# A change to a kernel

A Trainium2 kernel in raw Bass for eight cores. Each change is traced through the code before it is run; then its result is given, and at the end why.

## The inputs

From the reference program:

~~~python
D_MODEL = 1024
BATCH = 16
SEQ = 4096
DEPTH = 2
MOBA_HEADS = 8
MOBA_HEAD_DIM = D_MODEL // 16
MOBA_WIDTH = MOBA_HEADS * MOBA_HEAD_DIM
MOBA_BLOCK = 256
MOBA_TOP_BLOCKS = 3
MOBA_QUERY_BLOCK = 128
ROPE_THETA = 500000.0
ROPE_DIM = MOBA_HEAD_DIM // 4
GLA_HEADS = 4
GLA_KEY_DIM = D_MODEL // 8
GLA_VAL_DIM = D_MODEL // 8
GLA_K_WIDTH = GLA_HEADS * GLA_KEY_DIM
GLA_V_WIDTH = GLA_HEADS * GLA_VAL_DIM
GLA_GATE_RANK = 16
GLA_GATE_TAU = 16.0
GLA_CHUNK = 64
N_BRANCHES = 2
IN_SPLITS = (MOBA_WIDTH, MOBA_WIDTH, MOBA_WIDTH, GLA_K_WIDTH, GLA_K_WIDTH, GLA_V_WIDTH, GLA_V_WIDTH, GLA_GATE_RANK, D_MODEL, D_MODEL)
IN_COLS = 3 * MOBA_WIDTH + 2 * GLA_K_WIDTH + 2 * GLA_V_WIDTH + GLA_GATE_RANK + N_BRANCHES * D_MODEL
FFN_DIM = 7 * D_MODEL // 2
N_EXPERTS = 8
TOP_K = 2
EXPERT_DIM = 7 * D_MODEL // 2
MOE_TOKEN_BLOCK = 1024
N_DENSE_LAYERS = (DEPTH + 1) // 2
N_MOE_LAYERS = DEPTH // 2
DEEPNORM_ALPHA = (2 * DEPTH) ** 0.25
DEEPNORM_BETA = (8 * DEPTH) ** -0.25
def setup_inputs(seed: int = 0) -> dict:
    key = jax.random.key(seed)
    ks = jax.random.split(key, 20)
    def nrm(k, shape, scale):
        return jax.random.normal(k, shape, jnp.float32) * scale
    return {
        "x": nrm(ks[0], (BATCH, SEQ, D_MODEL), 1.0),
        "w_in": nrm(ks[1], (DEPTH, D_MODEL, IN_COLS), D_MODEL ** -0.5),
        "w_gla_gate_up": nrm(ks[2], (DEPTH, GLA_GATE_RANK, GLA_K_WIDTH), GLA_GATE_RANK ** -0.5),
        "b_gla_gate": nrm(ks[3], (DEPTH, GLA_K_WIDTH), 0.1),
        "gla_norm_g": 1.0 + nrm(ks[4], (DEPTH, GLA_V_WIDTH), 0.02),
        "w_branch_a": nrm(ks[5], (DEPTH, MOBA_WIDTH, D_MODEL), MOBA_WIDTH ** -0.5 * DEEPNORM_BETA),
        "w_branch_b": nrm(ks[6], (DEPTH, GLA_V_WIDTH, D_MODEL), GLA_V_WIDTH ** -0.5 * DEEPNORM_BETA),
        "w_out": nrm(ks[7], (DEPTH, D_MODEL, D_MODEL), D_MODEL ** -0.5 * DEEPNORM_BETA),
        "ln_mix_g": 1.0 + nrm(ks[8], (DEPTH, D_MODEL), 0.02),
        "ln_mix_b": nrm(ks[9], (DEPTH, D_MODEL), 0.02),
        "ffn_w_gate": nrm(ks[10], (N_DENSE_LAYERS, D_MODEL, FFN_DIM), D_MODEL ** -0.5),
        "ffn_w_up": nrm(ks[11], (N_DENSE_LAYERS, D_MODEL, FFN_DIM), D_MODEL ** -0.5),
        "ffn_w_down": nrm(ks[12], (N_DENSE_LAYERS, FFN_DIM, D_MODEL), FFN_DIM ** -0.5 * DEEPNORM_BETA),
        "moe_w_router": nrm(ks[13], (N_MOE_LAYERS, D_MODEL, N_EXPERTS), D_MODEL ** -0.5),
        "moe_w_gate": nrm(ks[14], (N_MOE_LAYERS, N_EXPERTS, D_MODEL, EXPERT_DIM), D_MODEL ** -0.5),
        "moe_w_up": nrm(ks[15], (N_MOE_LAYERS, N_EXPERTS, D_MODEL, EXPERT_DIM), D_MODEL ** -0.5),
        "moe_w_down": nrm(ks[16], (N_MOE_LAYERS, N_EXPERTS, EXPERT_DIM, D_MODEL), EXPERT_DIM ** -0.5 * DEEPNORM_BETA),
        "ln_ffn_g": 1.0 + nrm(ks[17], (DEPTH, D_MODEL), 0.02),
        "ln_ffn_b": nrm(ks[18], (DEPTH, D_MODEL), 0.02),
    }
~~~

## The kernel

This version passes the check below. Parts that the changes do not touch are left out, as marked.

~~~python
import math
from contextlib import ExitStack
import numpy as np
import concourse.bass as bass
import concourse.mybir as mybir
from concourse.bass_utils import run_bass_kernel_spmd
F32 = mybir.dt.float32
BF16 = mybir.dt.bfloat16
I32 = mybir.dt.int32
AF = mybir.ActivationFunctionType
ALU = mybir.AluOpType
AX = mybir.AxisListType
D = 1024
DEPTH = 2
# ... lines 15 to 17 left out
FF = 3584
NE = 8
IN_COLS = 5648
ALPHA = (2 * DEPTH) ** 0.25
LN_EPS = 1e-5
G = 512
NEG = -240000.0
BIG = 1.0e30
# ... lines 26 to 46 left out
        self.eng = eng
# ... lines 48 to 53 left out
        self.stream = None
        self.dval = 0
class Sched:
# ... lines 57 to 59 left out
        self.ops = {e: [] for e in ENGS}
# ... lines 61 to 64 left out
    def res(self, name):
        r = Res(name)
        self.all_res.append(r)
        return r
    def _newsem(self, name):
        self.nsem += 1
        return self.stack.enter_context(self.nc.semaphore(f"{name[:40]}_{self.nsem}"))
# ... lines 72 to 99 left out
    def op(self, eng, fn, reads=(), writes=()):
# ... lines 101 to 105 left out
        st = Stream(name)
        st.sem = self._newsem(name[:48])
        return st
    def dma(self, q, out, in_, reads=(), writes=(), sres=None, load=True, stream=None, fn=None):
        o = Op(q, fn if fn is not None else (lambda e: e.dma_start(out=out, in_=in_)))
        o.is_dma = True
        st = stream if stream is not None else (sres.stream_w if load else sres.stream_r)
        if stream is None and (st is None or st.count >= DMA_EPOCH or st.q != q):
            fl = self.free_streams[q]
            while fl and fl[-1].count >= DMA_EPOCH - 64:
                fl.pop()
            if fl:
                st = fl.pop()
            else:
                st = Stream(sres.name + ("_w" if load else "_r"))
                st.sem = self._newsem(st.name[:48])
                st.q = q
            self.live_streams.append(st)
            if load:
                sres.stream_w = st
            else:
                sres.stream_r = st
        st.count += 1
        o.stream = st
        o.dval = st.count * 16
        self._collect(o, reads, writes)
        self.ops[q].append(o)
        return o
# ... lines 134 to 142 left out
        for st in self.live_streams:
            self.free_streams[st.q].append(st)
        self.live_streams = []
    def emit(self, final_tokens=()):
        nc = self.nc
        esems = {}
        for e in ENGS:
            cnt = 0
            ep = 0
            for o in self.ops[e]:
# ... lines 153 to 160 left out
                if (e, ep) not in esems:
                    esems[(e, ep)] = self._newsem(f"s_{e}_{ep}")
        stats = {e: [0, 0] for e in ENGS}
        def run(e):
            def body(eng):
                known = {}
                for o in self.ops[e]:
                    need = {}
                    for t in o.deps:
                        if t.is_dma:
                            sem, val = t.stream.sem, t.dval
                        else:
                            sem, val = esems[(t.eng, t.epoch)], t.val
# ... lines 174 to 176 left out
                    for k, (sem, val) in need.items():
# ... lines 178 to 180 left out
                        eng.wait_ge(sem, val)
# ... lines 182 to 184 left out
                    if o.is_dma:
                        ins.then_inc(o.stream.sem, 16)
                    elif o.needs_inc:
                        ins.then_inc(esems[(e, o.epoch)], 1)
                if e == "pool":
                    for t in final_tokens:
                        eng.wait_ge(t.stream.sem, t.dval)
# ... lines 192 to 202 left out
def block_table():
    tab = {}
# ... lines 205 to 207 left out
        tab[key] = n
        n += 1
    for l in range(DEPTH):
        for name, _ in INP:
# ... lines 212 to 232 left out
    def __init__(self, S=4096, NSEQ=2, layers=(0, 1), do_mix=True, do_ffn=True, dbg=False, parts="AB", skip=()):
        self.S = S
        self.NSEQ = NSEQ
        self.T = S * NSEQ
# ... lines 237 to 243 left out
def build_program(cfg):
    S_, NSEQ, T = cfg.S, cfg.NSEQ, cfg.T
# ... lines 246 to 249 left out
    def din(name, shape, dt=F32):
        return nc.dram_tensor(name, list(shape), dt, kind="ExternalInput").ap()
# ... lines 252 to 263 left out
    f_d = din("ffn_w_down", [1, FF, D])
# ... lines 265 to 280 left out
    m_rT = din("moe_w_router_T", [NE, D])
    NTT = T // 128
    NGRP = (2 * T + NE * 511) // 512
# ... lines 284 to 289 left out
    tab, NBLKS = block_table()
    BASE_M = tab[("m", 0, "g", 0)]
    wsc_d = nc.dram_tensor("wsc", [BASE_M, 128, 4096], BF16, kind="Internal").ap()
    wsm = nc.dram_tensor("wsm", [NE * 21, 128, 4096], BF16, kind="Internal").ap()
# ... lines 294 to 296 left out
    wsc = _W()
    x1s = nc.dram_tensor("x1s", [T, D], F32, kind="Internal").ap()
    xs1 = nc.dram_tensor("xs1", [T, D], F32, kind="Internal").ap()
    yas = nc.dram_tensor("yas", [T // G, 128, 4, G], BF16, kind="Internal").ap()
    s2t = nc.dram_tensor("s2t", [NSLOT, 1], I32, kind="Internal").ap()
    ygs = nc.dram_tensor("ygs", [NSLOT, D], F32, kind="Internal").ap()
    y_out = nc.dram_tensor("y", [T, D], F32, kind="ExternalOutput").ap()
    dbg_t = {}
    if cfg.dbg:
        NGT = T // G
# ... lines 307 to 309 left out
    with ExitStack() as top:
        S = Sched(nc, top)
        r_wsc = [S.res(f"wsc{i}") for i in range(NBLKS)]
        r_x1s = [S.res(f"x1s{i}") for i in range(T // G)]
        r_xs1 = [S.res(f"xs1{i}") for i in range(T // G)]
        r_yas = [S.res(f"yas{i}") for i in range(T // G)]
        final_tokens = []
        r_dbg = S.res("dbg")
        pre = {"st": None, "ops": []}
        def pre_begin(name):
            pre["st"] = S.new_stream(name)
            pre["ops"] = []
        def pre_end():
            for o in pre["ops"]:
                o.dval = pre["st"].count * 16
        def conv(key, src, view):
            b = tab[key]
            if view == "c8":
                dst = wsc[b].rearrange("p (c n) -> p c n", c=8)
                s = src.rearrange("(c p) n -> p c n", p=128)
# ... lines 330 to 335 stand in the diff
            pre["ops"].append(S.dma("pool", dst, s, writes=[r_wsc[b]], sres=r_wsc[b], load=True, stream=pre["st"]))
        def prepass_layer(l):
            pre_begin(f"pre_l{l}a")
            for name, off in INP[:3]:
                conv((l, name), w_in[l][:, off:off + 512], "c8")
            pre_end()
            pre_begin(f"pre_l{l}")
            for name, off in INP[3:]:
                conv((l, name), w_in[l][:, off:off + 512], "c8")
            conv((l, "lg"), w_in[l][:, LG_OFF:LG_OFF + 16], "lg")
            conv((l, "wa"), w_ba[l], "c4")
            conv((l, "wb"), w_bb[l], "c4")
            conv((l, "wo0"), w_o[l][:, 0:512], "c8")
            conv((l, "wo1"), w_o[l][:, 512:1024], "c8")
            pre_end()
        def prepass_ffn():
            pre_begin("pre_ffn")
# ... lines 353 to 359 stand in the diff
                pre_begin(f"pre_moe{e}")
                for i in range(7):
                    conv(("m", e, "g", i), m_g[0][e][:, i * 512:(i + 1) * 512], "c8")
                    conv(("m", e, "u", i), m_u[0][e][:, i * 512:(i + 1) * 512], "c8")
                    conv(("m", e, "d", i), m_d[0][e][i * 512:(i + 1) * 512, :], "c4")
                pre_end()
        sbn = {"n": 0}
        def sb(st, name, shape, dt):
            sbn["n"] += 1
            return st.enter_context(nc.sbuf_tensor(f"{name}_{sbn['n']}", list(shape), dt))
        psb = [top.enter_context(nc.psum_tensor(f"ps{i}", [128, 512], F32)) for i in range(8)]
        r_ps = [S.res(f"ps{i}") for i in range(8)]
        identb = sb(top, "identb", [128, 128], BF16)
        r_ident = S.res("ident")
        S.dma("pool", identb[:], c_ident, writes=[r_ident], sres=r_ident)
        lgR = sb(top, "lgR", [128, T // 128, NE], F32)
        r_lgR = S.res("lgR")
        identf = sb(top, "identf", [128, 128], F32)
        r_identf = S.res("identf")
        S.dma("pool", identf[:], c_ident, writes=[r_identf], sres=r_identf)
        wring = []
        r_wring = []
        wstate = {"i": 0}
        def set_ring(st, n):
            wring[:] = [sb(st, f"wring{i}", [128, 4096], BF16) for i in range(n)]
            r_wring[:] = [S.res(f"wring{i}") for i in range(n)]
            wstate["i"] = 0
        def wload(key, view):
            i = wstate["i"] % len(wring)
            wstate["i"] += 1
            b = tab[key]
            if view == "lg":
                S.dma("sp", wring[i][:, 0:128], wsc[b][:, 0:128], reads=[r_wsc[b]], writes=[r_wring[i]], sres=r_wring[i])
            else:
                S.dma("sp", wring[i][:], wsc[b], reads=[r_wsc[b]], writes=[r_wring[i]], sres=r_wring[i])
            t = wring[i]
            if view == "c8":
                v = t[:].rearrange("p (c n) -> p c n", c=8)
            elif view == "c4":
                v = t[:].rearrange("p (c n) -> p c n", c=4)
            else:
                v = t[:, 0:128].rearrange("p (c n) -> p c n", c=8)
            return v, r_wring[i]
        def MM(out, lhsT, rhs, start, stop, R, W, **kw):
            S.op("pe", lambda e: e.matmul(out, lhsT=lhsT, rhs=rhs, start=start, stop=stop, **kw), reads=R, writes=W)
        def TR(out, in_, ident, R, W):
            S.op("pe", lambda e: e.transpose(out=out, in_=in_, identity=ident), reads=R, writes=W)
        def ACT(out, in_, func, R, W, **kw):
            S.op("act", lambda e: e.activation(out=out, in_=in_, func=func, **kw), reads=R, writes=W)
        def V(eng, meth, R, W, **kw):
            S.op(eng, lambda e: getattr(e, meth)(**kw), reads=R, writes=W)
        def layer_norm_tile(st_tiles, tin, r_tin, gb, bb, r_gbl, out, r_out, eng="dve"):
            stt, r_st = st_tiles
            V("dve", "bn_stats", [r_tin], [r_st], out=stt[:, 0:6], in_=tin[:, 0:512])
            V("dve", "bn_stats", [r_tin], [r_st], out=stt[:, 6:12], in_=tin[:, 512:1024])
            V("dve", "bn_aggr", [r_st], [r_st], out=stt[:, 12:14], in_=stt[:, 0:12])
            V("dve", "tensor_scalar_add", [r_st], [r_st], out=stt[:, 13:14], in0=stt[:, 13:14], scalar1=LN_EPS)
            ACT(stt[:, 13:14], stt[:, 13:14], AF.Sqrt, [r_st], [r_st])
            V("dve", "reciprocal", [r_st], [r_st], out=stt[:, 13:14], in_=stt[:, 13:14])
            V("dve", "tensor_scalar", [r_tin, r_st], [r_tin], out=tin[:], in0=tin[:], scalar1=stt[:, 12:13],
# ... lines 420 to 425 stand in the diff
            pst = [3, 4]
            PACCS, PTR, PMISC = (2, 5), 6, 7
            def cload(st, name, shape, dt, src, q="pool"):
                t = sb(st, name, shape, dt)
                r = S.res(name)
                S.dma(q, t[:], src, writes=[r], sres=r)
                return t, r
            with ExitStack() as st:
              if "A" in cfg.parts:
                  set_ring(st, 4)
                  cc, r_cc = cload(st, "cc", [128, NTS, 16], F32, c_cc.rearrange("(t p) k -> p t k", p=128))
                  ss, r_ss = cload(st, "ss", [128, NTS, 16], F32, c_ss.rearrange("(t p) k -> p t k", p=128))
                  cmb, r_cmb = cload(st, "cmb", [128, 4, 512], BF16, c_cmb.rearrange("c p n -> p c n"))
                  oh, r_oh = cload(st, "oh", [16, S_], BF16, c_oh)
                  onesb = sb(st, "onesb", [128, 1], BF16)
                  r_ones = S.res("onesb")
                  V("pool", "memset", [], [r_ones], ap=onesb[:], constant=1.0)
                  zerob = sb(st, "zerob", [128, 512], BF16)
# ... lines 444 to 452 left out
                  NXB = 2
                  xf = [sb(st, f"xf{i}", [128, D], F32) for i in range(NXB)]
                  r_xf = [S.res(f"xf{i}") for i in range(NXB)]
                  xb = [sb(st, f"xb{i}", [128, D], BF16) for i in range(NXB)]
                  r_xb = [S.res(f"xb{i}") for i in range(NXB)]
                  xT = sb(st, "xT", [128, 8, G], BF16)
                  r_xT = S.res("xT")
# ... lines 460 to 489 left out
                  ring = {"big": 0, "st": 0, "pt": 0, "x": 0}
                  def nbig():
                      i = pbig[ring["big"] % len(pbig)]
                      ring["big"] += 1
                      return i
                  def prelude(s, g):
                      QTb, r_QTb, BTb, r_BTb = QTs[g % 2], r_QTs[g % 2], BTs[g % 2], r_BTs[g % 2]
                      tok0 = s * S_ + g * G
                      gi = tok0 // G
                      for t in range(4):
                          i = ring["x"] % NXB
                          ring["x"] += 1
                          r0 = tok0 + t * 128
                          S.dma("sp", xf[i][:], x_src[r0:r0 + 128, :], reads=[r_xsrc[gi]], writes=[r_xf[i]], sres=r_xf[i])
                          ACT(xb[i][:], xf[i][:], AF.Copy, [r_xf[i]], [r_xb[i]])
                          ptr = psb[PTR][:].bitcast(BF16).rearrange("p (c n) -> p c n", c=8)
# ... lines 506 to 573 left out
                      for t in range(4 if "gate" not in cfg.skip else 0):
# ... lines 575 to 577 left out
                          pg = psb[PMISC][:, 128:256]
# ... lines 579 to 610 left out
                  def attend(s, g, pre):
                      QTb, r_QTb, BTb, r_BTb = QTs[g % 2], r_QTs[g % 2], BTs[g % 2], r_BTs[g % 2]
                      tok0 = s * S_ + g * G
                      gi = tok0 // G
# ... lines 615 to 638 left out
                      def emit_pv(h, c):
                          gk = c // 4
                          a_i = h % 2
                          PACC = PACCS[a_i]
                          acc = psb[PACC][:, 0:260].rearrange("p (q d) -> p q d", q=4)
# ... lines 644 to 686 left out
            with ExitStack() as st:
              if "B" in cfg.parts:
# ... lines 689 to 706 left out
                  NXB = 2
                  xf = [sb(st, f"xf_B{i}", [128, D], F32) for i in range(NXB)]
                  r_xf = [S.res(f"xf{i}") for i in range(NXB)]
                  xb = [sb(st, f"xb_B{i}", [128, D], BF16) for i in range(NXB)]
                  r_xb = [S.res(f"xb{i}") for i in range(NXB)]
                  xT = sb(st, "xT_B", [128, 8, G], BF16)
                  r_xT = S.res("xT")
# ... lines 714 to 743 left out
                  sg = sb(st, "sg_B", [128, 2, G], F32)
# ... lines 745 to 747 left out
                  tin = [sb(st, f"tin_B{i}", [128, D], F32) for i in range(2)]
                  r_tin = [S.res(f"tin{i}") for i in range(2)]
                  x1o = [sb(st, f"x1o_B{i}", [128, D], F32) for i in range(2)]
                  r_x1o = [S.res(f"x1o{i}") for i in range(2)]
                  lst = sb(st, "lst_B", [128, 16], F32)
                  r_lst = S.res("lst")
# ... lines 754 to 758 left out
                  ring = {"big": 0, "x": 0, "ln": 0}
                  pbigB = [0, 1, 2, 4, 5]
                  def nbig():
                      i = pbigB[ring["big"] % len(pbigB)]
                      ring["big"] += 1
                      return i
                  for s in range(NSEQ):
                      V("pool", "memset", [], [r_stf[0]], ap=stf[:], constant=0.0)
                      V("pool", "memset", [], [r_stb[0]], ap=stb[:], constant=0.0)
                      for g in range(NG):
                          tok0 = s * S_ + g * G
                          gi = tok0 // G
                          for t in range(4):
                              i = ring["x"] % NXB
                              ring["x"] += 1
                              r0 = tok0 + t * 128
                              S.dma("pool", xf[i][:], x_src[r0:r0 + 128, :], reads=[r_xsrc[gi]], writes=[r_xf[i]], sres=r_xf[i])
                              ACT(xb[i][:], xf[i][:], AF.Copy, [r_xf[i]], [r_xb[i]])
                              ptr = psb[PTR][:].bitcast(BF16).rearrange("p (c n) -> p c n", c=8)
# ... lines 778 to 860 left out
                          for t in range(4):
# ... lines 862 to 871 left out
                              for h in range(GH):
                                  V("dve", "tensor_scalar", [r_ps[PO], r_hn], [r_ob], out=ob[:, h * 128:(h + 1) * 128],
                                    in0=po[:, h * 128:(h + 1) * 128], scalar1=hn[:, 24 + 2 * h:25 + 2 * h], scalar2=hn[:, 32 + h:33 + h],
                                    op0=ALU.subtract, op1=ALU.mult)
                              V("dve", "tensor_tensor", [r_ob, r_gnt], [r_ob], out=ob[:], in0=ob[:], in1=gnt[:], op=ALU.mult)
                              V("dve", "tensor_tensor", [r_ob, r_rgs[t]], [r_yb], out=yb[:], in0=ob[:], in1=rgs[:, t, :], op=ALU.mult)
                              for kc in range(4):
                                  TR(ptr4[:, kc, :], yb[:, kc * 128:(kc + 1) * 128], identb[:], [r_yb, r_ident], [r_ps[PTR]])
                              V("dve", "tensor_copy", [r_ps[PTR]], [r_ybT], out=ybT[:, :, t * 128:(t + 1) * 128], in_=ptr4[:, 0:4, :])
                          wa_v, rwa = wload((l, "wa"), "c4")
                          wb_v, rwb = wload((l, "wb"), "c4")
                          for half in range(2):
                              ga_v, rga = wload((l, f"ga{half}"), "c8")
                              gb_v, rgb = wload((l, f"gb{half}"), "c8")
                              for mm_ in range(4):
                                  m = half * 4 + mm_
                                  cs = slice(mm_ * 128, (mm_ + 1) * 128)
                                  ms = slice(m * 128, (m + 1) * 128)
                                  pi = nbig()
                                  for c in range(8):
                                      MM(psb[pi][:], ga_v[:, c, cs], xT[:, c, :], c == 0, c == 7, [r_xT, rga], [r_ps[pi]])
                                  ACT(sg[:, 0, :], psb[pi][:], AF.Sigmoid, [r_ps[pi]], [r_sg[0]])
                                  pi = nbig()
                                  for c in range(4):
                                      MM(psb[pi][:], wa_v[:, c, ms], yaT[:, c, :], c == 0, c == 3, [r_yaT, rwa], [r_ps[pi]])
                                  V("dve", "tensor_tensor", [r_ps[pi], r_sg[0]], [r_sg[0]], out=sg[:, 0, :], in0=psb[pi][:], in1=sg[:, 0, :], op=ALU.mult)
                                  pi = nbig()
                                  for c in range(8):
                                      MM(psb[pi][:], gb_v[:, c, cs], xT[:, c, :], c == 0, c == 7, [r_xT, rgb], [r_ps[pi]])
                                  ACT(sg[:, 1, :], psb[pi][:], AF.Sigmoid, [r_ps[pi]], [r_sg[1]])
                                  pi = nbig()
                                  for c in range(4):
                                      MM(psb[pi][:], wb_v[:, c, ms], ybT[:, c, :], c == 0, c == 3, [r_ybT, rwb], [r_ps[pi]])
                                  V("dve", "tensor_tensor", [r_ps[pi], r_sg[1]], [r_sg[1]], out=sg[:, 1, :], in0=psb[pi][:], in1=sg[:, 1, :], op=ALU.mult)
                                  V("dve", "tensor_tensor", [r_sg[0], r_sg[1]], [r_mT], out=mT[:, m, :], in0=sg[:, 0, :], in1=sg[:, 1, :], op=ALU.add)
                          if cfg.dbg:
                              final_tokens.append(S.dma("pool", dbg_t["ybT"][gi], ybT[:], reads=[r_ybT], writes=[r_dbg], sres=r_dbg))
                              final_tokens.append(S.dma("pool", dbg_t["mT"][gi], mT[:], reads=[r_mT], writes=[r_dbg], sres=r_dbg))
                          wo_v0, rwo0 = wload((l, "wo0"), "c8")
                          wo_v1, rwo1 = wload((l, "wo1"), "c8")
                          for t in range(4):
                              i = ring["ln"] % 2
                              ring["ln"] += 1
                              r0 = tok0 + t * 128
                              S.dma("pool", tin[i][:], x_src[r0:r0 + 128, :], reads=[r_xsrc[gi]], writes=[r_tin[i]], sres=r_tin[i])
                              for half, (wv_, rw_) in enumerate(((wo_v0, rwo0), (wo_v1, rwo1))):
                                  pi = nbig()
                                  for c in range(8):
                                      MM(psb[pi][:], mT[:, c, t * 128:(t + 1) * 128], wv_[:, c, :], c == 0, c == 7, [r_mT, rw_], [r_ps[pi]])
                                  hs = slice(half * 512, (half + 1) * 512)
                                  V("dve", "scalar_tensor_tensor", [r_ps[pi], r_tin[i]], [r_tin[i]], out=tin[i][:, hs], in0=tin[i][:, hs],
                                    scalar=ALPHA, in1=psb[pi][:], op0=ALU.mult, op1=ALU.add)
                              layer_norm_tile((lst, r_lst), tin[i], r_tin[i], lnm_g, lnm_b, [r_lng, r_lnb], x1o[i][:], r_x1o[i], eng="dve")
                              if router:
                                  for e in range(NE):
                                      V("dve", "scalar_tensor_tensor", [r_x1o[i], r_wrB], [r_tin[i], r_lgR], out=tin[i][:], in0=x1o[i][:], scalar=1.0,
                                        in1=wrB[:, e, :], op0=ALU.mult, op1=ALU.mult, accum_out=lgR[:, r0 // 128, e:e + 1])
# ... lines 929 to 1076 stand in the diff
            NT = T // 128
            wsc_rows = wsm.rearrange("b p n -> (b p) n")
            moe_blk0 = [r_wsc[tab[("m", e, "g", 0)]] for e in range(NE)]
            r_s2t = S.res("s2t")
            r_s2t_parts = []
            r_yg = [S.res(f"yg{j}") for j in range(NGRP)]
            PTR, PMISC = 6, 7
            with ExitStack() as so:
                set_ring(so, 6)
                lg = sb(so, "mlg", [128, NT, 32], F32)
                r_lg = S.res("mlg")
                selm = sb(so, "selm", [128, NT, NE], F32)
                hot1 = sb(so, "hot1", [128, NT, NE], F32)
                hot2 = sb(so, "hot2", [128, NT, NE], F32)
                rankg = sb(so, "rankg", [128, NT, NE], F32)
                r_rt = S.res("route")
                cwk = sb(so, "cwk", [128, NT, 2], F32)
                r_cwk = S.res("cwk")
                run = sb(so, "runc", [128, 48], F32)
# ... lines 1096 to 1104 left out
                with ExitStack() as st:
                    if not cfg.do_mix:
                        wr = sb(st, "wr", [128, NE, D], F32)
                        r_wr = S.res("wr")
                        for e in range(NE):
                            S.dma("pool", wr[:, e, :], m_rT[e].partition_broadcast(128), writes=[r_wr], sres=r_wr)
                        xf = [sb(st, f"rxf{i}", [128, D], F32) for i in range(2)]
                        r_xf = [S.res(f"rxf{i}") for i in range(2)]
                        junk = sb(st, "rjunk", [128, D], F32)
                        r_junk = S.res("rjunk")
# ... lines 1115 to 1124 left out
                    cmp3 = sb(st, "cmp3", [128, NE, 16], F32)
                    ej = sb(st, "ej", [128, NGRP], F32)
                    widxf = sb(st, "widxf", [128, NGRP, 21], F32)
                    slotf = sb(st, "slotf", [128, NT, NE], F32)
                    stmp = sb(st, "rstmp", [128, NT, NE], F32)
# ... lines 1130 to 1136 left out
                    for i in range(NT):
                        b = i % 2
                        r0 = i * 128
# ... lines 1140 to 1146 left out
                        L = lg[:, i, 0:8]
                        m1 = lg[:, i, 8:9]
                        m2 = lg[:, i, 9:10]
                        L2 = lg[:, i, 18:26]
# ... lines 1151 to 1205 left out
                with ExitStack() as st:
# ... lines 1207 to 1210 left out
                    xT = sb(st, "exT", [128, 8, G], BF16)
                    r_xT = S.res("exT")
                    hT = sb(st, "ehT", [128, 28, G], BF16)
                    r_hT = [S.res(f"ehT{i}") for i in range(7)]
                    sgt = [sb(st, f"esgt{i}", [128, G], BF16) for i in range(2)]
                    r_sgt = [S.res(f"esgt{i}") for i in range(2)]
                    yo = [sb(st, f"eyo{i}", [128, D], F32) for i in range(4)]
                    r_yo = [S.res(f"eyo{i}") for i in range(4)]
                    ring = {"big": 0, "sg": 0}
                    pbig = [0, 1, 2, 3]
                    def nbig():
                        i = pbig[ring["big"] % len(pbig)]
                        ring["big"] += 1
                        return i
# ... lines 1225 to 1243 left out
                    for j in range(NGRP):
# ... lines 1245 to 1247 left out
                        for q in range(4):
                            PB = PTR if q % 2 == 0 else PMISC
                            ptr = psb[PB][:].bitcast(BF16).rearrange("p (c n) -> p c n", c=8)
# ... lines 1251 to 1253 left out
                        for bi in range(7):
                            wg_v, rwg = wload_dyn(j, bi, "c8")
                            wu_v, rwu = wload_dyn(j, 7 + bi, "c8")
                            for jn in range(4):
                                fc = bi * 4 + jn
                                js = slice(jn * 128, (jn + 1) * 128)
                                pg = nbig()
# ... lines 1261 to 1265 left out
                                pu = nbig()
# ... lines 1267 to 1269 left out
                        for half in range(2):
                            accp = [nbig() for _ in range(4)]
                            for bi in range(7):
                                wd_v, rwd = wload_dyn(j, 14 + bi, "c4")
                                for t in range(4):
                                    for jn in range(4):
                                        fc = bi * 4 + jn
                                        MM(psb[accp[t]][:], hT[:, fc, t * 128:(t + 1) * 128], wd_v[:, jn, half * 512:(half + 1) * 512],
                                           fc == 0, fc == 27, [r_hT[bi], rwd], [r_ps[accp[t]]])
                            hs = slice(half * 512, (half + 1) * 512)
# ... lines 1280 to 1285 left out
                with ExitStack() as st:
                    lnf_g = sb(st, "elnf_g", [128, D], F32)
                    lnf_b = sb(st, "elnf_b", [128, D], F32)
                    r_lnf = S.res("elnf")
# ... lines 1290 to 1295 left out
                    tin = [sb(st, f"otin{i}", [128, D], F32) for i in range(2)]
# ... lines 1297 to 1391 left out
    tab, _ = block_table()
# ... lines 1393 to 1398 left out
def kernel(**inputs):
    ncores = 8
    S_ = 4096
# ... lines 1402 to 1416 left out
    res = run_bass_kernel_spmd(nc, in_maps, core_ids=list(range(ncores)))
    out = np.concatenate([np.asarray(r["y"]).reshape(nseq, S_, D) for r in res.results], axis=0)
    return out.astype(np.float32)
~~~

## The check

Each version is built for the chip and then run in the instruction-level simulator with its race detector on. The run must end, and the outputs must be finite and agree with the reference within bounds. A version can fail by a data race, a semaphore race, a deadlock, NaN or inf, wrong values, a read of memory that it has not written, or a refusal by the build. The simulator fills memory that was never written with NaN and refuses most reads of bytes that still belong to an earlier tile.

## Change 1, to the kernel above

~~~diff
--- before.py
+++ after.py
@@ -330,6 +330,12 @@
             elif view == "c4":
                 dst = wsc[b].rearrange("p (c n) -> p c n", c=4)
                 s = src.rearrange("(c p) n -> p c n", p=128)
+            elif view == "d":
+                for half in range(2):
+                    dst = wsc[b][:, half * 2048:(half + 1) * 2048].rearrange("p (c n) -> p c n", c=4)
+                    s = src[:, half * 512:(half + 1) * 512].rearrange("(c p) n -> p c n", p=128)
+                    pre["ops"].append(S.dma("pool", dst, s, writes=[r_wsc[b]], sres=r_wsc[b], load=True, stream=pre["st"]))
+                return
             elif view == "lg":
                 dst = wsc[b][:, 0:128].rearrange("p (c n) -> p c n", c=8)
                 s = src.rearrange("(c p) n -> p c n", p=128)
@@ -353,7 +359,7 @@
             for i in range(7):
                 conv(("f", "g", i), f_g[0][:, i * 512:(i + 1) * 512], "c8")
                 conv(("f", "u", i), f_u[0][:, i * 512:(i + 1) * 512], "c8")
-                conv(("f", "d", i), f_d[0][i * 512:(i + 1) * 512, :], "c4")
+                conv(("f", "d", i), f_d[0][i * 512:(i + 1) * 512, :], "d")
             pre_end()
         def prepass_moe(experts=range(NE)):
             for e in experts:
@@ -420,6 +426,21 @@
               scalar2=stt[:, 13:14], op0=ALU.subtract, op1=ALU.mult)
             V(eng, "tensor_tensor", [r_tin] + r_gbl, [r_tin], out=tin[:], in0=tin[:], in1=gb[:], op=ALU.mult)
             V(eng, "tensor_tensor", [r_tin] + r_gbl, [r_out], out=out, in0=tin[:], in1=bb[:], op=ALU.add)
+        def ln_stats(x, r_x, stt, r_st, k):
+            V("dve", "bn_stats", [r_x], [r_st], out=stt[:, k, 0:6], in_=x[:, 0:512])
+            V("dve", "bn_stats", [r_x], [r_st], out=stt[:, k, 6:12], in_=x[:, 512:1024])
+            V("dve", "bn_aggr", [r_st], [r_st], out=stt[:, k, 12:14], in_=stt[:, k, 0:12])
+        def ln_rstd(stt, r_st, ks, eps):
+            V("dve", "tensor_scalar_add", [r_st], [r_st], out=stt[:, ks, 14], in0=stt[:, ks, 13], scalar1=eps)
+            ACT(stt[:, ks, 14], stt[:, ks, 14], AF.Sqrt, [r_st], [r_st])
+        def ln_coef(stt, r_st, ks):
+            V("dve", "reciprocal", [r_st], [r_st], out=stt[:, ks, 14], in_=stt[:, ks, 14])
+            V("dve", "scalar_tensor_tensor", [r_st], [r_st], out=stt[:, ks, 15], in0=stt[:, ks, 12], scalar=-1.0, in1=stt[:, ks, 14],
+              op0=ALU.mult, op1=ALU.mult)
+        def ln_apply(x, r_x, stt, r_st, k, gb, bb, r_gb, out, r_out):
+            ACT(x[:], x[:], AF.Identity, [r_x, r_st], [r_x], scale=stt[:, k, 14:15], bias=stt[:, k, 15:16])
+            V("pool", "tensor_tensor", [r_x] + r_gb, [r_x], out=x[:], in0=x[:], in1=gb[:], op=ALU.mult)
+            V("pool", "tensor_tensor", [r_x] + r_gb, [r_out], out=out, in0=x[:], in1=bb[:], op=ALU.add)
         def phase_mixer(l, x_src, r_xsrc, hooks=(), router=False):
             hooks = list(hooks)
             pbig = [0, 1]
@@ -929,148 +950,114 @@
                               S.dma("pool", x1s[r0:r0 + 128, :], x1o[i][:], reads=[r_x1o[i]], writes=[r_x1s[gi]], sres=r_x1o[i], load=False)
             S.barrier()
         def phase_ffn(l, dst, r_dst, is_final):
-            moe = (l % 2 == 1)
+            NGRPS = T // G
             with ExitStack() as st:
-                set_ring(st, 6)
+                set_ring(st, 8)
                 lnf_g = sb(st, "lnf_g", [128, D], F32)
                 lnf_b = sb(st, "lnf_b", [128, D], F32)
                 r_lnf = S.res("lnf")
                 S.dma("pool", lnf_g[:], ln_fg[l].partition_broadcast(128), writes=[r_lnf], sres=r_lnf)
                 S.dma("pool", lnf_b[:], ln_fb[l].partition_broadcast(128), writes=[r_lnf], sres=r_lnf)
-                xf = [sb(st, f"fxf{i}", [128, D], F32) for i in range(2)]
-                r_xf = [S.res(f"fxf{i}") for i in range(2)]
+                xf = [[sb(st, f"fxf{i}_{t}", [128, D], F32) for t in range(4)] for i in range(2)]
+                r_xf = [[S.res(f"fxf{i}_{t}") for t in range(4)] for i in range(2)]
                 xb = [sb(st, f"fxb{i}", [128, D], BF16) for i in range(2)]
                 r_xb = [S.res(f"fxb{i}") for i in range(2)]
-                xT = sb(st, "fxT", [128, 8, G], BF16)
-                r_xT = S.res("fxT")
+                xT = [sb(st, f"fxT{i}", [128, 8, G], BF16) for i in range(2)]
+                r_xT = [[S.res(f"fxT{i}_{t}") for t in range(4)] for i in range(2)]
                 hT = sb(st, "hT", [128, 28, G], BF16)
                 r_hT = [S.res(f"hT{i}") for i in range(7)]
-                sgt = [sb(st, f"sgt{i}", [128, G], BF16) for i in range(2)]
-                r_sgt = [S.res(f"sgt{i}") for i in range(2)]
-                tin = [sb(st, f"ftin{i}", [128, D], F32) for i in range(4)]
-                r_tin = [S.res(f"ftin{i}") for i in range(4)]
-                yo = [sb(st, f"fyo{i}", [128, D], F32) for i in range(4)]
-                r_yo = [S.res(f"fyo{i}") for i in range(4)]
-                lst = sb(st, "flst", [128, 16], F32)
+                sgt = [sb(st, f"sgt{i}", [128, G], BF16) for i in range(3)]
+                r_sgt = [S.res(f"sgt{i}") for i in range(3)]
+                yo = [sb(st, f"fyo{i}", [128, D], F32) for i in range(2)]
+                r_yo = [S.res(f"fyo{i}") for i in range(2)]
+                lst = sb(st, "flst", [128, 4, 16], F32)
                 r_lst = S.res("flst")
-                if moe:
-                    wr = sb(st, "wr", [128, NE, D], F32)
-                    r_wr = S.res("wr")
-                    for e in range(NE):
-                        S.dma("pool", wr[:, e, :], m_rT[e].partition_broadcast(128), writes=[r_wr], sres=r_wr)
-                    acc = sb(st, "macc", [128, 4, D], F32)
-                    r_acc = [S.res(f"macc{t}") for t in range(4)]
-                    lg = sb(st, "mlg", [128, 4, 32], F32)
-                    r_lg = [S.res(f"mlg{t}") for t in range(4)]
-                    junk = sb(st, "mjunk", [128, D], F32)
-                    r_junk = S.res("mjunk")
-                ring = {"big": 0, "x": 0, "sg": 0, "ln": 0}
-                pbig = [0, 1, 2, 3]
-                pdn = [4, 5]
-                PTR = 6
+                ring = {"big": 0, "sg": 0, "yo": 0}
+                PTR = 7
                 def nbig():
-                    i = pbig[ring["big"] % len(pbig)]
+                    i = ring["big"] % 7
                     ring["big"] += 1
                     return i
-                for gi in range(T // G):
-                    tok0 = gi * G
+                def load_x(gi):
                     for t in range(4):
-                        i = ring["x"] % 2
-                        ring["x"] += 1
-                        r0 = tok0 + t * 128
-                        S.dma("pool", xf[i][:], x1s[r0:r0 + 128, :], reads=[r_x1s[gi]], writes=[r_xf[i]], sres=r_xf[i])
-                        ACT(xb[i][:], xf[i][:], AF.Copy, [r_xf[i]], [r_xb[i]])
-                        ptr = psb[PTR][:].bitcast(BF16).rearrange("p (c n) -> p c n", c=8)
-                        for c in range(8):
-                            TR(ptr[:, c, :], xb[i][:, c * 128:(c + 1) * 128], identb[:], [r_xb[i], r_ident], [r_ps[PTR]])
-                        V("dve", "tensor_copy", [r_ps[PTR]], [r_xT], out=xT[:, :, t * 128:(t + 1) * 128], in_=ptr)
-                        if moe:
-                            for e in range(NE):
-                                V("dve", "tensor_tensor", [r_xf[i], r_wr], [r_junk], out=junk[:], in0=xf[i][:],
-                                  in1=wr[:, e, :], op=ALU.mult)
-                                V("dve", "tensor_reduce", [r_junk], [r_lg[t]], out=lg[:, t, e:e + 1], in_=junk[:], axis=AX.X, op=ALU.add)
-                            L = lg[:, t, 0:8]
-                            m1 = lg[:, t, 8:9]
-                            m2 = lg[:, t, 9:10]
-                            E1 = lg[:, t, 10:18]
-                            L2 = lg[:, t, 18:26]
-                            V("dve", "tensor_reduce", [r_lg[t]], [r_lg[t]], out=m1, in_=L, axis=AX.X, op=ALU.max)
-                            V("dve", "tensor_scalar", [r_lg[t]], [r_lg[t]], out=E1, in0=L, scalar1=m1, scalar2=None, op0=ALU.is_ge)
-                            V("dve", "scalar_tensor_tensor", [r_lg[t]], [r_lg[t]], out=L2, in0=E1, scalar=-BIG, in1=L, op0=ALU.mult, op1=ALU.add)
-                            V("dve", "tensor_reduce", [r_lg[t]], [r_lg[t]], out=m2, in_=L2, axis=AX.X, op=ALU.max)
-                            V("dve", "tensor_scalar", [r_lg[t]], [r_lg[t]], out=E1, in0=L, scalar1=m2, scalar2=None, op0=ALU.is_ge)
-                            V("dve", "tensor_scalar", [r_lg[t]], [r_lg[t]], out=L2, in0=L, scalar1=m1, scalar2=None, op0=ALU.subtract)
-                            ACT(L2, L2, AF.Exp, [r_lg[t]], [r_lg[t]])
-                            V("dve", "tensor_tensor", [r_lg[t]], [r_lg[t]], out=L2, in0=L2, in1=E1, op=ALU.mult)
-                            V("dve", "tensor_reduce", [r_lg[t]], [r_lg[t]], out=lg[:, t, 26:27], in_=L2, axis=AX.X, op=ALU.add)
-                            V("dve", "reciprocal", [r_lg[t]], [r_lg[t]], out=lg[:, t, 26:27], in_=lg[:, t, 26:27])
-                            V("dve", "tensor_scalar", [r_lg[t]], [r_lg[t]], out=E1, in0=L2, scalar1=lg[:, t, 26:27], scalar2=None, op0=ALU.mult)
-                    for e in range(NE if moe else 1):
-                        kg = (lambda i: ("m", e, "g", i)) if moe else (lambda i: ("f", "g", i))
-                        ku = (lambda i: ("m", e, "u", i)) if moe else (lambda i: ("f", "u", i))
-                        kd = (lambda i: ("m", e, "d", i)) if moe else (lambda i: ("f", "d", i))
+                        r0 = gi * G + t * 128
+                        S.dma("sp", xf[gi % 2][t][:], x1s[r0:r0 + 128, :], reads=[r_x1s[gi]], writes=[r_xf[gi % 2][t]], sres=r_xf[gi % 2][t])
+                def cast_x(gi, t):
+                    V("pool", "tensor_copy", [r_xf[gi % 2][t]], [r_xb[t % 2]], out=xb[t % 2][:], in_=xf[gi % 2][t][:])
+                def trans_x(gi, t):
+                    ptr = psb[PTR][:].bitcast(BF16).rearrange("p (c n) -> p c n", c=8)
+                    for c in range(8):
+                        TR(ptr[:, c, :], xb[t % 2][:, c * 128:(c + 1) * 128], identb[:], [r_xb[t % 2], r_ident], [r_ps[PTR]])
+                    V("dve", "tensor_copy", [r_ps[PTR]], [r_xT[gi % 2][t]], out=xT[gi % 2][:, :, t * 128:(t + 1) * 128], in_=ptr)
+                def wload_half(bi, half):
+                    i = wstate["i"] % len(wring)
+                    wstate["i"] += 1
+                    b = tab[("f", "d", bi)]
+                    S.dma("sp", wring[i][:, 0:2048], wsc[b][:, half * 2048:(half + 1) * 2048], reads=[r_wsc[b]], writes=[r_wring[i]], sres=r_wring[i])
+                    return wring[i][:, 0:2048].rearrange("p (c n) -> p c n", c=4), r_wring[i]
+                def norm(gi):
+                    x, rx = xf[gi % 2], r_xf[gi % 2]
+                    ln_rstd(lst, r_lst, slice(0, 4), LN_EPS)
+                    ln_coef(lst, r_lst, slice(0, 4))
+                    for t in range(4):
+                        i = ring["yo"] % 2
+                        ring["yo"] += 1
+                        r0 = gi * G + t * 128
+                        ln_apply(x[t], rx[t], lst, r_lst, t, lnf_g, lnf_b, [r_lnf], yo[i][:], r_yo[i])
+                        o = S.dma("sp", dst[r0:r0 + 128, :], yo[i][:], reads=[r_yo[i]], writes=[r_dst[gi]], sres=r_yo[i], load=False)
+                        if is_final:
+                            final_tokens.append(o)
+                load_x(0)
+                for t in range(4):
+                    cast_x(0, t)
+                    trans_x(0, t)
+                for gi in range(NGRPS):
+                    xTb, r_xTb = xT[gi % 2], r_xT[gi % 2]
+                    for bi in range(7):
+                        wg_v, rwg = wload(("f", "g", bi), "c8")
+                        wu_v, rwu = wload(("f", "u", bi), "c8")
+                        for j in range(4):
+                            fc = bi * 4 + j
+                            js = slice(j * 128, (j + 1) * 128)
+                            pg = nbig()
+                            for c in range(8):
+                                MM(psb[pg][:], wg_v[:, c, js], xTb[:, c, :], c == 0, c == 7, r_xTb + [rwg], [r_ps[pg]])
+                            k = ring["sg"] % 3
+                            ring["sg"] += 1
+                            ACT(sgt[k][:], psb[pg][:], AF.Silu, [r_ps[pg]], [r_sgt[k]])
+                            pu = nbig()
+                            for c in range(8):
+                                MM(psb[pu][:], wu_v[:, c, js], xTb[:, c, :], c == 0, c == 7, r_xTb + [rwu], [r_ps[pu]])
+                            V("dve", "tensor_tensor", [r_ps[pu], r_sgt[k]], [r_hT[bi]], out=hT[:, fc, :], in0=psb[pu][:], in1=sgt[k][:], op=ALU.mult)
+                        if bi == 1 and gi > 0:
+                            norm(gi - 1)
+                        if bi == 3 and gi + 1 < NGRPS:
+                            load_x(gi + 1)
+                        if bi == 6 and gi + 1 < NGRPS:
+                            cast_x(gi + 1, 0)
+                            cast_x(gi + 1, 1)
+                    for half in range(2):
+                        accp = [nbig() for _ in range(4)]
                         for bi in range(7):
-                            wg_v, rwg = wload(kg(bi), "c8")
-                            wu_v, rwu = wload(ku(bi), "c8")
-                            for j in range(4):
-                                fc = bi * 4 + j
-                                js = slice(j * 128, (j + 1) * 128)
-                                pg = nbig()
-                                for c in range(8):
-                                    MM(psb[pg][:], wg_v[:, c, js], xT[:, c, :], c == 0, c == 7, [r_xT, rwg], [r_ps[pg]])
-                                k = ring["sg"] % 2
-                                ring["sg"] += 1
-                                ACT(sgt[k][:], psb[pg][:], AF.Silu, [r_ps[pg]], [r_sgt[k]])
-                                pu = nbig()
-                                for c in range(8):
-                                    MM(psb[pu][:], wu_v[:, c, js], xT[:, c, :], c == 0, c == 7, [r_xT, rwu], [r_ps[pu]])
-                                V("dve", "tensor_tensor", [r_ps[pu], r_sgt[k]], [r_hT[bi]], out=hT[:, fc, :], in0=psb[pu][:], in1=sgt[k][:], op=ALU.mult)
-                        dblocks = []
-                        for half in range(2):
-                            accp = [nbig() for _ in range(4)]
-                            for bi in range(7):
-                                wd_v, rwd = wload(kd(bi), "c4")
-                                for t in range(4):
-                                    for j in range(4):
-                                        fc = bi * 4 + j
-                                        MM(psb[accp[t]][:], hT[:, fc, t * 128:(t + 1) * 128], wd_v[:, j, half * 512:(half + 1) * 512],
-                                           fc == 0, fc == 27, [r_hT[bi], rwd], [r_ps[accp[t]]])
-                            hs = slice(half * 512, (half + 1) * 512)
+                            wd_v, rwd = wload_half(bi, half)
                             for t in range(4):
-                                if moe:
-                                    cw = lg[:, t, 10 + e:11 + e]
-                                    if e == 0:
-                                        V("dve", "tensor_scalar", [r_ps[accp[t]], r_lg[t]], [r_acc[t]], out=acc[:, t, hs], in0=psb[accp[t]][:],
-                                          scalar1=cw, scalar2=None, op0=ALU.mult)
-                                    else:
-                                        V("dve", "scalar_tensor_tensor", [r_ps[accp[t]], r_lg[t], r_acc[t]], [r_acc[t]], out=acc[:, t, hs],
-                                          in0=psb[accp[t]][:], scalar=cw, in1=acc[:, t, hs], op0=ALU.mult, op1=ALU.add)
-                                else:
-                                    if half == 0:
-                                        i = t
-                                        r0 = tok0 + t * 128
-                                        S.dma("pool", tin[i][:], x1s[r0:r0 + 128, :], reads=[r_x1s[gi]], writes=[r_tin[i]], sres=r_tin[i])
-                                        dblocks.append(i)
-                                    i = dblocks[t]
-                                    V("dve", "scalar_tensor_tensor", [r_ps[accp[t]], r_tin[i]], [r_tin[i]], out=tin[i][:, hs], in0=tin[i][:, hs],
-                                      scalar=ALPHA, in1=psb[accp[t]][:], op0=ALU.mult, op1=ALU.add)
-                                    if half == 1:
-                                        r0 = tok0 + t * 128
-                                        layer_norm_tile((lst, r_lst), tin[i], r_tin[i], lnf_g, lnf_b, [r_lnf], yo[i][:], r_yo[i], eng="pool")
-                                        o = S.dma("pool", dst[r0:r0 + 128, :], yo[i][:], reads=[r_yo[i]], writes=[r_dst[gi]], sres=r_yo[i], load=False)
-                                        if is_final:
-                                            final_tokens.append(o)
-                    if moe:
+                                for j in range(4):
+                                    fc = bi * 4 + j
+                                    MM(psb[accp[t]][:], hT[:, fc, t * 128:(t + 1) * 128], wd_v[:, j, :],
+                                       fc == 0, fc == 27, [r_hT[bi], rwd], [r_ps[accp[t]]])
+                            if gi + 1 < NGRPS and bi in (2, 5):
+                                t = half * 2 + bi // 3
+                                trans_x(gi + 1, t)
+                                if t < 2:
+                                    cast_x(gi + 1, t + 2)
+                        hs = slice(half * 512, (half + 1) * 512)
+                        x, rx = xf[gi % 2], r_xf[gi % 2]
                         for t in range(4):
-                            i = t
-                            r0 = tok0 + t * 128
-                            S.dma("pool", tin[i][:], x1s[r0:r0 + 128, :], reads=[r_x1s[gi]], writes=[r_tin[i]], sres=r_tin[i])
-                            V("dve", "scalar_tensor_tensor", [r_acc[t], r_tin[i]], [r_tin[i]], out=tin[i][:], in0=tin[i][:],
-                              scalar=ALPHA, in1=acc[:, t, :], op0=ALU.mult, op1=ALU.add)
-                            layer_norm_tile((lst, r_lst), tin[i], r_tin[i], lnf_g, lnf_b, [r_lnf], yo[i][:], r_yo[i], eng="pool")
-                            o = S.dma("pool", dst[r0:r0 + 128, :], yo[i][:], reads=[r_yo[i]], writes=[r_dst[gi]], sres=r_yo[i], load=False)
-                            if is_final:
-                                final_tokens.append(o)
+                            V("dve", "scalar_tensor_tensor", [r_ps[accp[t]], rx[t]], [rx[t]], out=x[t][:, hs], in0=x[t][:, hs],
+                              scalar=ALPHA, in1=psb[accp[t]][:], op0=ALU.mult, op1=ALU.add)
+                            if half == 1:
+                                ln_stats(x[t], rx[t], lst, r_lst, t)
+                norm(NGRPS - 1)
             S.barrier()
         def phase_moe(l, dst, r_dst, is_final):
             IOA = bass.IndirectOffsetOnAxis
~~~

### Trace

**Step 1. Inventory, in the diff's order.**
- `conv` gains the view `"d"`: two pool DMAs per block, each into half of `wsc[b]`, both with `writes=[r_wsc[b]]` and `stream=pre["st"]`.
- `prepass_ffn` uses `"d"` for the seven down blocks.
- New helpers `ln_stats`, `ln_rstd`, `ln_coef`, `ln_apply` work on a statistics tile `[128, 4, 16]`.
- `phase_ffn` is rewritten: weight ring 6 to 8, eight `xf` tiles, two `xT`, three `sgt`, two `yo`, `lst` `[128,4,16]`; banks 0 to 6 rotate and bank 7 takes transposes; x loads, weight loads and stores go on `sp`; the MoE branch is removed.

**Step 2. Layout of a `"d"` block.**
The source is `[512, 1024]`. For half 0, `src[:, 0:512]` becomes p, c=4, n=512, and the destination columns 0:2048 become c=4, n=512. Half 1 fills 2048:4096. `wload_half` reads `half * 2048:(half + 1) * 2048` and views it as c=4. Element (p, c, n) is row c·128+p, output column half·512+n, which `wd_v[:, j, :]` pairs with `hT[:, bi*4+j]`. The layout agrees, and all columns are written.

**Step 3. Dependencies of the two new DMAs.**
Every earlier view issues one DMA per block, at the end of `conv`, so within a pre stream each `r_wsc[b]` was written once. Now the same resource is written twice in succession. Does the second DMA depend on the first?

`dma` calls `self._collect(o, reads, writes)` with `writes=[r_wsc[b]]` both times. Collecting a write normally records the resource's previous writer as a dependency. The body of `_collect` is left out, so an exception for one stream cannot be excluded; none is visible in the printed code.

If the dependency is recorded, which value does it wait for? At creation, `o.dval = st.count * 16`. For i = 0 the order is g (count 1), u (2), d half 0 (3, value 48), d half 1 (4, value 64). A wait for 48 before half 1 would be met. However, `pre_end` then runs `for o in pre["ops"]: o.dval = pre["st"].count * 16`.

The count at that point is 7 × (1 + 1 + 2) = 28, so every operation in the list gets 448, half 0 included, because it was appended to `pre["ops"]` too. `emit` runs later and reads `sem, val = t.stream.sem, t.dval`, the mutated value. It follows with `eng.wait_ge(sem, val)`.

**Step 4. Running the pool queue by hand.**
On pool: g0 is issued, u0 is issued, d0 half 0 is issued. Before d0 half 1 the queue waits for `pre_ffn` to reach 448. The three issued DMAs can raise it to only 48. The other 25 are d0 half 1 itself and operations behind it on the same pool queue, and no other queue increments this stream, since `conv` issues everything with `"pool"`. The Trainium skill states that semaphore waits happen on the issuing sequencer before dispatch, so nothing behind the wait can start. The semaphore stops at 48 and the wait asks for 448.

Could the omitted filter around `need` drop it? `known` starts empty and at this point pool has had no reason to have waited on this stream, so a filter on values already observed would not remove a first wait of 448. Only a rule that ignores a same-stream or same-queue DMA predecessor would. Such a rule is not printed.

**Step 5. Order in the FFN loop: x buffers.**
Is a buffer overwritten too soon? In gi = 1, `norm(0)` at bi 1 uses `xf[0]`; `load_x(2)` at bi 3 rewrites `xf[0]`, later in program order and with `r_xf[0][t]` named by both. In the last trip `gi + 1 < NGRPS` is false, so nothing is loaded, and `norm(NGRPS - 1)` follows the loop.

For gi = 0: casts of tiles 0 and 1 at bi 6; then half 0 at bi 2 gives t = 0, transpose, cast 2 into `xb[0]`; bi 5 gives t = 1, cast 3 into `xb[1]`; half 1 gives t = 2 and 3. Each tile is cast before it is transposed, and `xT[1]` is complete before gi = 1.

**Step 6. PSUM banks.**
Per group 56 banks are drawn for gate and up, then 4 and 4. 56 mod 7 is 0, so in gi = 0 half 0 gets banks 0 to 3 and half 1 gets 4, 5, 6, 0. Half 1 reuses bank 0 after its evacuation, tracked by `r_ps[0]`. Transposes stay in bank 7, away from open accumulation groups. Each group is alone in its bank, so one group's start flag does not clear another's bits.

**Step 7. Statistics and operands.**
`bn_aggr` writes 12 and 13; slot 14 becomes sqrt(var + eps), then its reciprocal; slot 15 becomes −mean·rstd. `ln_apply` computes rstd·x − mean·rstd, the same normalisation as before. All four k are written at half 1 before `norm` reads `slice(0, 4)`, and the next group's stats come after that read. Pool operands are all SBUF, and each DVE update has one PSUM input, which the Trainium skill permits.

**Step 8. Space.**
Ring 64 KiB, norm gains 8, `xf` 32, `xb` 4, `xT` 16, `hT` 28, `sgt` 3, `yo` 8, `lst` 0.25: about 163 KiB, plus under 3 KiB of permanent tiles printed. That is far below about 208 KiB.

**Step 9. Weighing.**
The loop, banks, layout and arithmetic close. The open fault is the split conversion: a second writer of `r_wsc[b]` in a stream whose operations are all raised to the final count. With an ordinary write-after-write dependency, the second half waits for a total that includes itself, on every schedule. The forecast is a deadlock on the pool queue during `prepass_ffn`, at the first down block; the residual doubt is the unprinted `_collect`.

Verdict before the run: it deadlocks (chance of passing: 27 in 100).

### Result

The version deadlocked.

~~~text
DeadlockException: Deadlock detected!
simulate(): machine quiescent with 5 timeline(s) still parked — deadlock:
  Core 0: PL waits for an instruction of its own.
  Core 0: PL is stuck at I-166107 (EventSemaphore, just before kernel.py:110): pre_ffn_17 (Sem116) is 48 and must be >= 448. PL I-166108 (DMACopy, kernel.py:110) would add 16, but comes 1 instruction after this wait, on the same engine; 24 more instructions would add to it.
  Core 0: SP is stuck at I-173910 (EventSemaphore, just before kernel.py:110): s_dve_0_50 (Sem149) is 1074 and must be >= 1139. DVE I-136466 (TensorScalarPtr, kernel.py:416) would add 1, but comes 1 instruction after I-136465, where DVE is stuck; 10925 more instructions would add to it.
  Core 0: DVE is stuck at I-136465 (EventSemaphore, just before kernel.py:416): s_pool_0_52 (Sem151) is 6 and must be >= 7. PL I-166277 (Memset, kernel.py:416) would add 1, but comes 170 instructions after I-166107, where PL is stuck; 220 more instructions would add to it.
  Core 0: PE is stuck at I-11057 (EventSemaphore, just before kernel.py:412): s_dve_0_50 (Sem149) is 1074 and must be >= 1079. DVE I-136466 (TensorScalarPtr, kernel.py:416) would add 1, but comes 1 instruction after I-136465, where DVE is stuck; 10925 more instructions would add to it.
  Core 0: ACT is stuck at I-111665 (EventSemaphore, just before kernel.py:414): s_pe_0_47 (Sem146) is 2672 and must be >= 2684. PE I-11061 (Matmult, kernel.py:412) would add 1, but comes 4 instructions after I-11057, where PE is stuck; 9327 more instructions would add to it.
~~~

## Trying a fix

Steps 3 and 4 found this fault. The message's `pre_ffn_17` at 48, with 448 demanded at I-166107, is the wait of the first down block's second half. I-166108 plus 24 more instructions make the missing 25 increments, all behind PL's wait; the other four engines stall behind PL.

~~~diff
--- before.py
+++ after.py
@@ -335,5 +335,5 @@
                     dst = wsc[b][:, half * 2048:(half + 1) * 2048].rearrange("p (c n) -> p c n", c=4)
                     s = src[:, half * 512:(half + 1) * 512].rearrange("(c p) n -> p c n", p=128)
-                    pre["ops"].append(S.dma("pool", dst, s, writes=[r_wsc[b]], sres=r_wsc[b], load=True, stream=pre["st"]))
+                    pre["ops"].append(S.dma("pool", dst, s, writes=[r_wsc[b]] if half == 0 else [], sres=r_wsc[b], load=True, stream=pre["st"]))
                 return
             elif view == "lg":
~~~

The halves write disjoint columns, so they need no order between them. Only half 0 registers as writer; its target stays 448, the count of all 28 DMAs, so a weight load that waits for it also waits for half 1. No semaphore or space is added. The risk is a fault in the rewritten FFN loop, which the deadlock kept from running, or an unprinted rule in `_collect`; the traced order and layout make both unlikely. Chance of passing: 86 in 100.

The patched version passed the check.

The run confirms that the whole rewritten loop ends within the bounds once half 1 no longer registers as a writer; the patched version was not run on a chip. The patch cures the fault: the halves need no mutual order, and readers still wait for both through half 0's raised value. It gives up no part of the change. Every other printed `conv` view issues one DMA per block, so no second place needs mending.

## Why change 1 failed

The rule that decides the case is that a wait must not need increments queued behind it. It comes from the code and the message, and the Trainium skill's DMA page puts semaphore waits on the issuing sequencer before dispatch, so a chip would hang too (not run). Before the change, `pre_end` raised the values likewise, but each block had one DMA, so no operation in the stream depended on another.

The trace in hindsight. The forecast was right, and steps 3 and 4 decided it. Step 3 left open whether `_collect` records the previous writer, and step 4 whether a rule in the left-out lines drops a same-queue predecessor; the printed wait settles both doubts. Steps 5 to 8, which close the rewritten FFN loop, are borne out in the simulator by the patched version, which changes only one line.

To carry over. When a change splits one DMA into two that write the same resource on a stream whose completion values are later raised to the final total, check whether the second now waits for the first: that wait includes increments queued behind itself.
